# A change to a kernel

A Trainium2 kernel in raw Bass. Each change is traced through the code before it is run; then its result is given, and at the end why.

## The inputs

From the reference program:

~~~python
D_MODEL = 1024
BATCH = 1
SEQ = 512
DEPTH = 1
DEC_BATCH = 8
DEC_SEQ = 8
PAST_LEN = 2048
PAGE_SIZE = 128
N_HEADS = 8
N_KV = 2
HPG = N_HEADS // N_KV
HEAD_DIM = 64
ATTN_WIDTH = N_HEADS * HEAD_DIM
POOL_WIDTH = D_MODEL - ATTN_WIDTH
POOL_WINDOWS = (2, 4, 8, 16)
N_POOL_GROUPS = len(POOL_WINDOWS)
POOL_GROUP = POOL_WIDTH // N_POOL_GROUPS
POOL_HIST = max(POOL_WINDOWS) - 1
BLK = 64
N_SELECT = 16
WINDOW = 512
CMP_HIDDEN = 2 * HEAD_DIM
D_FF = 4 * D_MODEL
Q_BLOCK = 128
KV_WIDTH = N_KV * 2 * HEAD_DIM
PROJ_WIDTH = ATTN_WIDTH + 3 * KV_WIDTH + 3 * N_HEADS + POOL_WIDTH
SPLITS = (ATTN_WIDTH, ATTN_WIDTH + KV_WIDTH, ATTN_WIDTH + 2 * KV_WIDTH,
          ATTN_WIDTH + 3 * KV_WIDTH, ATTN_WIDTH + 3 * KV_WIDTH + 3 * N_HEADS)
BLOCKS_PER_PAGE = PAGE_SIZE // BLK
SCALE = HEAD_DIM ** -0.5
FORCE_SCORE = float(HPG + 1)
NORM_EPS = 1e-6
NEG = -1e30
kernel_name = "hymba_nsa_poolformer_decoder_step"
_drawn_inputs = setup_inputs
def setup_inputs(seed: int = 0) -> dict:
    key = jax.random.key(seed)
    ks = jax.random.split(key, 20)
    n_pages = PAST_LEN // PAGE_SIZE
    n_used = DEC_BATCH * n_pages
    n_pool = n_used + n_used // 4
    wk = min(WINDOW, PAST_LEN)
    nrm = lambda k, shape, scale=1.0: scale * jax.random.normal(k, shape, jnp.float32)
    page_table = jax.random.permutation(ks[0], n_pool)[:n_used].reshape(DEC_BATCH, n_pages).astype(jnp.int32)
    return {
        "x_prompt": nrm(ks[1], (BATCH, SEQ, D_MODEL)),
        "x_sample": nrm(ks[2], (DEC_BATCH, DEC_SEQ, D_MODEL)),
        "cache_cmp": nrm(ks[3], (DEPTH, n_pool, PAGE_SIZE, N_KV, 2, HEAD_DIM)),
        "cache_slc": nrm(ks[4], (DEPTH, n_pool, PAGE_SIZE, N_KV, 2, HEAD_DIM)),
        "state_win": nrm(ks[5], (DEPTH, DEC_BATCH, wk, N_KV, 2, HEAD_DIM)),
        "state_pool": nrm(ks[6], (DEPTH, DEC_BATCH, POOL_HIST, POOL_WIDTH)),
        "page_table": page_table,
        "g_attn": 1.0 + nrm(ks[7], (DEPTH, D_MODEL), 0.05),
        "w_in": nrm(ks[8], (DEPTH, D_MODEL, PROJ_WIDTH), D_MODEL ** -0.5),
        "cmp_pe": nrm(ks[9], (DEPTH, BLK, 2, HEAD_DIM), 0.1),
        "cmp_w1": nrm(ks[10], (DEPTH, 2, BLK, HEAD_DIM, CMP_HIDDEN), (BLK * HEAD_DIM) ** -0.5),
        "cmp_w2": nrm(ks[11], (DEPTH, 2, CMP_HIDDEN, HEAD_DIM), (2.0 / CMP_HIDDEN) ** 0.5),
        "w_pool": nrm(ks[12], (DEPTH, N_POOL_GROUPS, POOL_GROUP, POOL_GROUP), POOL_GROUP ** -0.5),
        "pool_scale": 1.0 + nrm(ks[13], (DEPTH, POOL_WIDTH), 0.1),
        "w_out": nrm(ks[14], (DEPTH, D_MODEL, D_MODEL), D_MODEL ** -0.5),
        "g_mlp": 1.0 + nrm(ks[15], (DEPTH, D_MODEL), 0.05),
        "w_up": nrm(ks[16], (DEPTH, D_MODEL, D_FF), D_MODEL ** -0.5),
        "w_down": nrm(ks[17], (DEPTH, D_FF, D_MODEL), D_FF ** -0.5),
        "g_final": 1.0 + nrm(ks[18], (D_MODEL,), 0.05),
    }
def setup_inputs(seed=0):
    import zlib
    import numpy as np
    out = dict(_drawn_inputs(seed))
    spreads = {}
    factors = {}
    for name, (base, spread) in spreads.items():
        noise = np.random.default_rng([zlib.crc32(name.encode()), seed]).standard_normal(out[name].shape)
        drawn = base * np.exp(spread * noise) if base else spread * noise
        out[name] = __import__('jax').numpy.asarray(drawn.astype(out[name].dtype))
    for name, factor in factors.items():
        out[name] = (out[name] * factor).astype(out[name].dtype)
    return out
~~~

## The kernel

This version passes the check below. Parts that the changes do not touch are left out, as marked.

~~~python
from contextlib import ExitStack
import concourse.bass as bass
from concourse import mybir
import numpy as np
ALU = mybir.AluOpType
ACT = mybir.ActivationFunctionType
AX = mybir.AxisListType
F32 = mybir.dt.float32
F32R = mybir.dt.float32r
BF16 = mybir.dt.bfloat16
I32 = mybir.dt.int32
U32 = mybir.dt.uint32
P = 128
D = 1024
KT_D = D // P
SEQ = 512
NB_SEQ = 8
DEC = 8
NS = NB_SEQ * DEC
TOK = SEQ + NS
HALF = TOK // 2
PTILES = SEQ // P
TILES = PTILES + 1
# ... lines 24 to 26 left out
HD = 64
NKV = 2
HPG = 4
# ... lines 30 to 32 left out
NBLK = PAST // BLK
# ... lines 34 to 51 left out
ROWW = GL0 + 24 - KV0
# ... lines 53 to 64 left out
def tables():
# ... lines 66 to 95 left out
    end = 64 * (np.arange(NBLK) + 1) - 1
# ... lines 97 to 101 left out
    pair = np.arange(NB_SEQ // 2)
# ... lines 103 to 121 left out
    at, out = 0, {}
# ... lines 123 to 128 left out
def view(v, *shape):
    if len(shape) == 1:
        return v
    names = "abcd"[:len(shape)]
    return v.rearrange(f"p ({' '.join(names)}) -> p {' '.join(names)}", **dict(zip(names, shape)))
LOW = KT_D * (ROWW + HPG * P)
# ... lines 135 to 140 left out
    at, out = start, {}
# ... lines 142 to 145 left out
def addresses():
    small, _ = tables()
    cw = columns(small)[1]
    core, low = stack(0, (("consts", cw), ("hT", KT_D * TOK), ("mixT", KT_D * TOK), ("small", 160), ("cols", 20),
                          ("zeros", 320), ("ones", P)))
    attention, zone = stack(low + LOW, (("rowsT", TILES * ROWW), ("qT", HPG * TOK), ("kT", 2 * TOK),
# ... lines 152 to 156 left out
    def sb(name, at, shape, dt=F32):
        return nc.alloc_sbuf_tensor_at(name, shape, dt, offset=SBUF0 + 4 * at)
    return sb
def place(nc, ctx, m):
    sb, a = placer(nc), addresses()
    small, _ = tables()
    m.ccols, cw = columns(small)
    m.consts = sb("consts", a["consts"], [P, cw])
    m.hT = sb("hT", a["hT"], [P, KT_D, TOK])
    m.mixT = sb("mixT", a["mixT"], [P, KT_D, TOK])
    m.small = sb("small", a["small"], [P, 160])
    m.cols = sb("cols", a["cols"], [P, 20])
# ... lines 169 to 174 stand in the diff
    m.banks = ctx.enter_context(nc.psum_tensor("banks", [P, 8, 512], F32))
    m.pb = [m.banks[:, i, :] for i in range(8)]
    pen = const(m, "pen").bitcast(BF16)
    m.pen_q = view(pen[:, 0:HPG * P], HPG, P)
    m.pen_k = pen[:, 512:1024]
    m.future, m.pick = view(pen[:, 1024:1280], 2, P), view(pen[:, 1280:1536], 2, P)
def place_project(nc, m):
    sb, a = placer(nc), addresses()
    low, zone = a["low"], a["zone"]
    m.x = sb("px", zone, [P, TILES, D])
    m.xh = sb("pxh", zone + 5120, [P, KT_D, TOK], F32R)
    m.xl = sb("pxl", a["mixT"], [P, KT_D, TOK], F32R)
# ... lines 187 to 190 left out
    slots = [zone + 19328] + [low + 2048 * s for s in range(3)]
# ... lines 192 to 201 left out
    m.rb = sb("prb", a["kT"], [P, TOK])
# ... lines 203 to 206 left out
def place_attention(nc, m):
    sb, a = placer(nc), addresses()
# ... lines 209 to 212 left out
    m.kT = sb("kT", a["kT"], [P, 2, TOK])
# ... lines 214 to 224 left out
    m.zone = sb("zone", a["zone"], [P, ZONE - LOW])
# ... lines 226 to 228 left out
    m.raw = [at(LOW, 2, CHUNKF), at(WORK + 5120, 2, CHUNKF)]
    m.w1 = [at(WORK + 5120 * s + 2 * CHUNKF, CHUNK_L, HID) for s in range(2)]
    z, low = a["zone"], a["low"]
# ... lines 232 to 255 left out
    m.sp = [at(w + 7744, 2720), m.rowsT[:, 0:4, :].rearrange("p a b -> p (a b)")[:, 0:2720]]
    a, n = m.ccols["pen"]
    m.skT = [m.kT[:, s, 0:SEQ] for s in range(2)] + m.spT[0:2] + [m.consts[:, a:a + 512], at(ZONE - 512, 512)]
    m.gt, m.eq = (m.qT[:, 2 * s:2 * s + 2, 0:SEQ].rearrange("p c (a b) -> p c a b", b=NBLK) for s in range(2))
def place_mlp(nc, m):
    sb, a = placer(nc), addresses()
# ... lines 262 to 274 stand in the diff
def bigconst(m, name):
    a, n = m.bcols[name]
# ... lines 277 to 283 left out
    at = (2 * n + e) * 4 + x
# ... lines 285 to 290 left out
def project(nc, m, sems, sem):
    pb = m.pb
# ... lines 293 to 302 left out
    xh_ready, xl_ready, wh_ready, wl_ready = sem("pxh_ready"), sem("pxl_ready"), sem("pwh_ready"), sem("pwl_ready")
    UNIT0 = 4
    rows_mm, ra_kept, rb_rows, unit_mm, tile_kept = (
# ... lines 306 to 310 left out
    sems.pool_kept, gate_step, idx_step = sem("pool_kept"), sem("gate_step"), sem("idx_step")
    pool_kept = sems.pool_kept
    sems.tile_kept, sems.ut_turned, sems.d_ready, sems.rows_b = tile_kept, ut_turned, d_ready, rb_rows
    sems.wl_ready, sems.states_out, sems.unit_mm = wl_ready, states_out, unit_mm
# ... lines 315 to 319 left out
    first = lambda i: 0 if i < PTILES else NS
# ... lines 321 to 328 left out
    def half(v, hf):
        return v[:, HALF * hf:HALF * hf + HALF]
    def on_sync(sp):
        sp.dma_start(m.consts[:, 0:P], m.c_small[:, 0:P]).then_inc(ident_in, 16)
# ... lines 333 to 335 left out
        for a, src in ((0, m.g_attn), (8, m.g_mlp), (16, m.pool_scale)):
            n = src.shape[1] // P
            sp.dma_start(m.colrows[a:a + n, :], src.rearrange("l (k p) -> (l k) p", p=P)).then_inc(cols_step, 16)
        wv = m.w_in_d[0].rearrange("(k p) n -> p k n", p=P)
        for c, (a, b) in enumerate(((KV0, KV0 + RA), (KV0 + RA, U0))):
# ... lines 341 to 343 left out
            if c == 0:
                sp.dma_start(m.consts[:, P:], m.c_small[:, P:]).then_inc(sems.const_in, 16)
# ... lines 346 to 354 left out
        sp.wait_ge(wl_ready, 4)
# ... lines 356 to 360 left out
        sp.wait_ge(wl_ready, UNIT0 + NU)
# ... lines 362 to 386 left out
    def on_gpsimd(pool):
# ... lines 388 to 392 left out
        pool.wait_ge(wl_ready, UNIT0 + 4)
        pool.wait_ge(sp_step, SP_TURNED)
        load_chunk(pool, m, sems, 0)
    def on_scalar(act):
        def square(i):
            act.activation(m.junk[first(i):P, :], m.x[first(i):P, i, :], ACT.Square,
                           accum_out=ss[first(i):P, i:i + 1]).then_inc(ss_ready, 1)
        def split_rows(c, h):
            act.wait_ge(rowsw_in[c][h], 16)
            act.activation(m.rows_h[c][:, 4 * h:4 * h + 4, :], m.rows_raw[c][:, 4 * h:4 * h + 4, :], ACT.Copy)\
               .then_inc(wh_ready, 1)
        def split_x(k):
            act.activation(m.xh[:, k, :], m.hT[:, k, :], ACT.Identity, scale=ga[:, k:k + 1]).then_inc(xh_ready, 1)
        def split_unit(u):
# ... lines 407 to 411 left out
            else:
                act.wait_ge(qw_in, 16)
                act.wait_ge(unit_mm, u - 3)
            act.activation(slot_unit(m.slot_h, u), raw_unit(u), ACT.Copy).then_inc(wh_ready, 1)
        def keep_rows(i):
            n, lo = rows(i), first(i)
            act.wait_ge(rows_mm, i + 1)
            src = pb[4 + i % 4]
            act.activation(m.rowsT[0:n, i, 0:KV], src[lo:P, 0:KV], ACT.Copy, scale=rstd[lo:P, i:i + 1])
            act.activation(m.rowsT[0:n, i, KV:2 * KV].rearrange("p (c g d) -> p g c d", c=2, g=NKV)[:, 0],
                           src[lo:P, KV:RA].rearrange("p (c d) -> p c d", c=2), ACT.Copy,
                           scale=rstd[lo:P, i:i + 1]).then_inc(ra_kept, 1)
# ... lines 424 to 464 left out
        for e, n in ((0, 4 * USAM), (1, 4 * USAM), (2, HIST)):
            act.wait_ge(ut_turned, e + 1)
            act.activation(m.utok[0:n, e, :], pb[5 + e][0:n, :], ACT.Copy).then_inc(ut_kept, 1)
# ... lines 468 to 473 left out
    def on_vector(dve):
# ... lines 475 to 488 left out
        def keep_rows(i):
            n, lo = rows(i), first(i)
            dve.wait_ge(rows_mm, TILES + i + 1)
            src, f = pb[4 + (TILES + i) % 4], rstd[lo:P, i:i + 1]
# ... lines 493 to 514 left out
        def mix(gi, steps):
            w = POOLW[gi]
            src, dst, other = m.uT[:, gi, :], m.pa, m.pbuf
            dve.wait_ge(tile_kept, gi + 1)
            s = 1
            while s < w:
# ... lines 521 to 525 left out
                src, dst, other = dst, other, dst
# ... lines 527 to 633 left out
    def on_tensor(pe):
        def project_rows(r):
# ... lines 636 to 643 left out
            for k in range(KT_D):
# ... lines 645 to 648 left out
                xh, xl = m.xh[:, k, t0:t0 + P], m.xl[:, k, t0:t0 + P]
                wh, wl = m.rows_h[c][:, k, :], m.rows_l[c][:, k, :]
# ... lines 651 to 654 left out
        def project_unit(u):
# ... lines 656 to 658 left out
            for k in range(KT_D):
                wh, wl = m.slot_h[u % 4][:, k, :], m.slot_l[u % 4][:, k, :]
# ... lines 661 to 666 left out
        for u in range(2 * TILES):
# ... lines 668 to 672 left out
            lo = first(i)
# ... lines 674 to 727 left out
    for hf in range(2):
# ... lines 729 to 737 left out
    pb = m.pb
# ... lines 739 to 961 left out
def prompt(nc, m, sems, sem):
    pb = m.pb
# ... lines 964 to 984 left out
    with nc.Block() as block:
# ... lines 986 to 1040 left out
            def sums(j, v):
                dve.wait_ge(scored, j * U + (v + 1))
                dve.tensor_reduce(nm(v), m.banks[:, 2 * (v % 2):2 * (v % 2) + 2, 0:width(v)], AX.X, ALU.min)\
                   .then_inc(smax, 1)
# ... lines 1045 to 1112 left out
        def _(pe):
            def scores(j, v):
                i, w = tile(v), width(v)
                bank = lambda g: pb[2 * (v % 2) + g]
# ... lines 1117 to 1130 left out
            def turn(j, v):
# ... lines 1132 to 1136 left out
                for g in range(2):
                    for k in range(n):
                        to = 64 * (n * g + k)
                        for h in range(2):
                            half = slice(64 * h, 64 * h + 64)
# ... lines 1142 to 1144 left out
            def values(j, u):
# ... lines 1146 to 1152 left out
                for k in range(i + 1):
                    for g in range(2):
                        last = pe.matmul(out(g), values_at(m, k, br)[:, HD * g:HD * g + HD],
                                         m.cpT[u % 2][:, :, 64 * ((i + 1) * g + k):64 * ((i + 1) * g + k) + 64],
                                         start=(br == 0 and k == 0), stop=False,
                                         skip_group_check=True)
# ... lines 1159 to 1191 left out
def sample(nc, m, sems, sem, ending):
    pb = m.pb
# ... lines 1194 to 1218 left out
    UN = 2 * X
# ... lines 1220 to 1228 left out
    def pack(eng, n, u):
# ... lines 1230 to 1237 left out
        dst = m.kst[(UN * n + u) % 3].rearrange("p (q g d) -> p q g d", g=NKV, d=HD)
        src = m.slot[2 * (n % 2) + e][:, x].rearrange("p q (g k) -> p q g k", g=NKV)[:, :, :, 0:HD]
# ... lines 1240 to 1336 left out
    def on_vector(dve):
# ... lines 1338 to 1384 left out
            dve.tensor_tensor(m.eq, m.eq, bigconst(m, "before").rearrange("p (c a b) -> p c a b", c=2, b=NBLK),
                              ALU.mult).then_inc(sel_step, 1)
# ... lines 1387 to 1412 left out
        for n in range(NPAIR + 1):
            if n < NPAIR:
# ... lines 1415 to 1420 left out
                dve.tensor_tensor_reduce(m.sp[n % 2][:, WIN0:WIN0 + WINDOW], bigconst(m, "s_win"), pb[4][:, :],
                                         1.0, -3e38, ALU.add, ALU.max, mx(n)[:, 5:6]).then_inc(win_summed, 1)
                for x in range(4):
# ... lines 1424 to 1426 left out
                    dve.tensor_tensor_reduce(m.sp[n % 2][:, a:a + 512], m.sp[n % 2][:, a:a + 512], pb[x][:, :],
                                             1.0, -3e38, ALU.add, ALU.max, mx(n)[:, x:x + 1]).then_inc(summed, 1)
# ... lines 1429 to 1447 left out
    def on_tensor(pe):
# ... lines 1449 to 1520 left out
        def values(n, i):
# ... lines 1522 to 1529 left out
            def out(e, g, r):
                return pb[4][rows_of(e, g), HD * r:HD * r + HD]
# ... lines 1532 to 1539 left out
            if i == X:
                for br in range(2):
                    for e, g in tiles:
                        pe.matmul(out(e, g, br), probs(m.spX[0:NS, :], P * br, e, g),
                                  values_at(m, PTILES, br, NS)[:, HD * g:HD * g + HD], start=False, stop=False,
                                  skip_group_check=True, tile_position=(0, 64 * e + 32 * g))
                for e, g in tiles:
                    last = pe.matmul(out(e, g, 2), probs(m.spX[0:NBLK, :], 2 * P, e, g),
                                     m.vc[:, 2 * n + e, HD * g:HD * g + HD], start=False, stop=True,
                                     skip_group_check=True, tile_position=(0, 64 * e + 32 * g))
# ... lines 1550 to 1577 left out
def load_w_out(eng, m, done, s, a, b):
    dst = m.raw_w[s][:, :, a:b]
    src = m.w_out[0][:, 512 * s + a:512 * s + b]
    for g in range(2):
        eng.dma_start(dst[HD * g:HD * g + HD, 0:HPG, :],
                      src[256 * g:256 * g + 256, :].rearrange("(j d) n -> d j n", d=HD)).then_inc(done, 16)
    eng.dma_start(dst[:, HPG:KT_D, :], src[512:D, :].rearrange("(k p) n -> p k n", p=P)).then_inc(done, 16)
def mlp(nc, m, sems, sem, ending):
    pb = m.pb
    ident = const(m, "ident")
    gf_in = sem("gf_in")
    xh_ready, xl_ready, wh_ready, wl_ready = sem("xh_ready"), sem("xl_ready"), sem("wh_ready"), sem("wl_ready")
    unit_mm, kept = sem("unit_mm"), sem("kept")
    sq_ready, sq_added, ssq_mm, var_ready, std_ready, rb_ready = (
        sem("sq_ready"), sem("sq_added"), sem("ssq_mm"), sem("m_var"), sem("m_std"), sem("rb_ready"))
    a_ready, ah_ready, al_ready = sem("a_ready"), sem("ah_ready"), sem("al_ready")
# ... lines 1594 to 1599 stand in the diff
    yv = lambda p: (m.small[:, 34:37], m.small[:, 32:34])[p]
    factor = lambda i: m.small[first(i):P, 32 + i:33 + i]
    first = lambda i: 0 if i < PTILES else NS
    tile = lambda i: slice(P * i, P * i + P) if i < PTILES else slice(TOK - P, TOK)
    W0 = 48
# ... lines 1605 to 1610 stand in the diff
    part_out = lambda p, r: pb[2 * (r % 2) + p][:, 0:(TOK - 2 * P, 2 * P)[p]]
    half = lambda v, hf: v[:, HALF * hf:HALF * hf + HALF]
    sqsum = m.relu[0]
    def wcols(t, k):
# ... lines 1615 to 1620 stand in the diff
        act.activation(wcols(m.wh, i), raw_cols(i), ACT.Copy).then_inc(wh_ready, 1)
    def split_low(dve, i, base):
        dve.wait_ge(wh_ready, base + (i + 1))
        dve.tensor_tensor(wcols(m.wl, i), raw_cols(i), wcols(m.wh, i).bitcast(F32), ALU.subtract)\
           .then_inc(wl_ready, 1)
    def low_mix(dve, c):
        k = MIX_ORDER[c]
        dve.wait_ge(xh_ready, c + 1)
        dve.tensor_tensor(m.xl[:, k, :], m.mixT[:, k, :], m.xh[:, k, :].bitcast(F32), ALU.subtract)\
           .then_inc(xl_ready, 1)
    def product(pe, i, k, xh, xl, first, end):
        w = (wcols(m.wh, i)[:, k, :], wcols(m.wl, i)[:, k, :])
        for part, (wi, x) in enumerate(((0, xh), (0, xl), (1, xh))):
            for hf in range(2):
                last = pe.matmul(out(i, hf), w[wi], half(x[:, k, :], hf), start=first and part == 0,
                                 stop=end and part == 2)
        return last
    def mix_scalar(act):
        for k in MIX_ORDER[:4]:
            act.activation(m.xh[:, k, :], m.mixT[:, k, :], ACT.Copy).then_inc(xh_ready, 1)
# ... lines 1641 to 1643 left out
    def early_scalar(act):
        act.wait_ge(sems.first_in, 48)
        act.activation(wcols(m.wh, 0), raw_cols(0), ACT.Copy).then_inc(wh_ready, 1)
    def early_vector(dve):
        split_low(dve, 0, 0)
    def early_tensor(pe):
        pe.wait_ge(wl_ready, 1)
        for c in range(4):
            pe.wait_ge(xl_ready, c + 1)
            product(pe, 0, MIX_ORDER[c], m.xh, m.xl, c == 0, False)
    ending.mix_scalar, ending.mix_vector = mix_scalar, mix_vector
    ending.scalar, ending.vector, ending.tensor = early_scalar, early_vector, early_tensor
    def on_sync(sp):
# ... lines 1657 to 1676 stand in the diff
                sp.dma_start(m.o_yp[0, P * i:P * i + P, :], m.y[:, i, :]).then_inc(y_out, 16)
            else:
# ... lines 1679 to 1681 left out
    def on_gpsimd(pool):
        for n in range(1, KT_D - 1):
            pool.wait_ge(sq_ready, n + 1)
# ... lines 1685 to 1690 stand in the diff
                if n > 1:
                    pool.wait_ge(sq_added, (KT_D - 2) * (p + 1) + n - 1)
                pool.tensor_tensor(sqsum[:, cols], sqsum[:, cols], m.sq[n % 2][:, cols], ALU.add)\
                    .then_inc(sq_added, 1)
    def on_scalar(act):
        def split(i, base=0, loaded=W0):
            split_high(act, i, loaded)
        act.wait_ge(ending.o_kept, NB_SEQ // 2)
        for k in MIX_ORDER[4:]:
            act.activation(m.xh[:, k, :], m.mixT[:, k, :], ACT.Copy).then_inc(xh_ready, 1)
        act.wait_ge(sems.ring_in[0], W0)
        split(1)
        split(2)
# ... lines 1704 to 1728 stand in the diff
                act.wait_ge(sq_added, (KT_D - 2) * (p + 1) + k - 2)
            cols = PARTS[p][1]
            act.activation((m.sq[k % 2] if k else sqsum)[:, cols], m.hT[:, k, cols], ACT.Square).then_inc(sq_ready, 1)
# ... lines 1732 to 1734 left out
        def scale(p, i):
            act.wait_ge(y_norm, 3 * p + Y_RSTD)
# ... lines 1737 to 1751 stand in the diff
                root(0)
            if i == 18:
                scale(0, 3)
        root(1)
        scale(1, 1)
    def on_vector(dve):
        def split(i, base=0):
            split_low(dve, i, base)
        for c in range(4, KT_D):
# ... lines 1761 to 1800 stand in the diff
            dve.wait_ge(y_turned, KT_D * p + k + 1)
            g = m.gfin[:, P * k:P * k + P]
            a, b = ((2, 4), (0, 2))[p]
            last = dve.tensor_tensor(m.y[:, a:b, P * k:P * k + P],
                                     pb[4 + 2 * (k % 2)][:, P * a:P * b].rearrange("p (i d) -> p i d", i=b - a),
                                     g.unsqueeze(1).broadcast_to([P, b - a, P]), ALU.mult)
# ... lines 1807 to 1809 left out
        def variance(p):
            a, b = ((2, 5), (0, 2))[p]
            dve.wait_ge(y_ssq, p + 1)
            dve.tensor_scalar(yv(p), pb[SSQ[p]][:, a:b], 1.0 / D, EPS, ALU.mult, ALU.add).then_inc(y_norm, 1)
# ... lines 1814 to 1816 left out
        def scale(p, i):
            dve.wait_ge(y_norm, 3 * p + Y_RSTD)
            dve.wait_ge(y_kept, KT_D * (p + 1))
# ... lines 1820 to 1841 stand in the diff
                variance(0)
            if i == 17:
                inverse(0)
            if i == 18:
                scale(0, 2)
            if i == 19:
                scale(0, 4)
# ... lines 1849 to 1851 left out
        scale(1, 0)
    def on_tensor(pe):
        for n in range(FIRST):
            pe.wait_ge(wl_ready, n + 1)
            if n >= 2:
                pe.wait_ge(kept, n - 1)
            for c, k in enumerate(MIX_ORDER):
                if n == 0 and c < 4:
                    continue
                if n == 0:
                    pe.wait_ge(xl_ready, c + 1)
                last = product(pe, n, k, m.xh, m.xl, c == 0, c == KT_D - 1)
            last.then_inc(unit_mm, 1)
        pe.wait_ge(sq_added, KT_D - 2)
        for hf in range(2):
            pe.matmul(pb[6 + hf][:, 0:HALF], m.ones[:, :], half(sqsum, hf), start=True, stop=False)
        pe.wait_ge(sq_ready, KT_D)
        for hf in range(2):
# ... lines 1870 to 1891 stand in the diff
                    between()
                if p == 0 and k == 0:
                    pe.wait_ge(al_ready, (NQ - 1) * 8 + kk + 1)
                wh, wl = wcols(m.wh, k)[:, kk, :], wcols(m.wl, k)[:, kk, :]
                for part, (w, x) in enumerate(((wh, m.ah), (wh, m.al), (wl, m.ah))):
                    last = pe.matmul(part_out(p, k), w, x[:, kk, cols], start=kk == 0 and part == 0,
                                     stop=kk == KT_D - 1 and part == 2)
            last.then_inc(unit_mm, 1)
        def turn(p, k):
            pe.wait_ge(kept, LAST + 8 * (p + 1) + k + 1)
# ... lines 1902 to 1907 left out
        def early_squares(p):
# ... lines 1909 to 1911 left out
            for i in PARTS[p][0]:
                pe.matmul(ssq[:, i:i + 1], sqsum[:, tile(i)], m.ones[:, 0:1], start=False, stop=False,
                          skip_group_check=True)
        def last_squares(p):
            pe.wait_ge(sq_ready, KT_D * (p + 2))
            for i in PARTS[p][0]:
                last = pe.matmul(pb[SSQ[p]][:, i:i + 1], m.sq[(KT_D - 1) % 2][:, tile(i)], m.ones[:, 0:1],
                                 start=False, stop=True, skip_group_check=True)
            last.then_inc(y_ssq, 1)
        def finish_first():
            turn(0, KT_D - 1)
# ... lines 1923 to 1935 stand in the diff
                          finish_first if (p, k) == (1, 0) else None)
# ... lines 1937 to 1941 left out
INPUTS = ["x_prompt", "x_sample", "cache_cmp", "cache_slc", "state_win", "state_pool", "page_table", "g_attn", "w_in",
          "cmp_pe", "cmp_w1", "cmp_w2", "w_pool", "pool_scale", "w_out", "g_mlp", "w_up", "w_down", "g_final"]
OUTPUTS = [("o_yp", (1, SEQ, D)), ("o_ys", (NB_SEQ, DEC, D)),
# ... lines 1945 to 1970 left out
def build(nc, m):
    with ExitStack() as ctx:
        place(nc, ctx, m)
        def sem(name):
            return ctx.enter_context(nc.semaphore(name))
        sems = Mem()
        sems.const_in, sems.wpool_in, sems.w2_in = sem("const_in"), sem("wpool_in"), sem("w2_in")
        sems.cleared = sem("cleared")
        sems.raw_in = [sem("raw_in0"), sem("raw_in1")]
        sems.slc_in = [[sem(f"slc_in{q}_{x}") for x in range(4)] for q in range(2)]
        sems.win_in = [sem("win_in0"), sem("win_in1")]
        sems.ring_in, sems.first_in = [sem("ring_in0"), sem("ring_in1")], sem("first_in")
# ... lines 1983 to 1985 left out
        sems.w1_in = [sem("w1_in0"), sem("w1_in1")]
# ... lines 1987 to 1991 left out
        last = mlp(nc, m, sems, sem, ending)
# ... lines 1993 to 2012 left out
~~~

## The check

Each version is built for the chip and then run in the instruction-level simulator with its race detector on. The run must end, and the outputs must be finite and agree with the reference within bounds. A version can fail by a data race, a semaphore race, a deadlock, NaN or inf, wrong values, a read of memory that it has not written, or a refusal by the build. The simulator fills memory that was never written with NaN and refuses most reads of bytes that still belong to an earlier tile. The race detector takes semaphore waits and drains, with what follows from them, as order. Queue order serves between TensorE's matmuls and transposes, except in the row-tile case below; on another engine it does not order a compute instruction's write after an earlier compute instruction's read, whatever the distance. It also counts as data races, when nothing orders them, two engines on one PSUM bank and 32-partition quadrant, reads included; two matmuls from different row tiles of one tiling mode into one bank and quadrant; and two Pool instructions in which different Q7 cores both read or both write the same 16 partitions, the cores being counted from each operand's start partition. A wait on an engine's compute instruction covers its earlier compute instructions. Most reads of SBUF or PSUM bytes last written under another tensor's name are refused, padding included.

## Change 1, to the kernel above

~~~diff
--- before.py
+++ after.py
@@ -169,6 +169,7 @@
     m.zeros = sb("zeros", a["zeros"], [1, 640], BF16)
     m.ones = sb("ones", a["ones"], [P, P])
     m.low = sb("low", a["low"], [P, LOW])
+    m.low_at = a["low"]
     m.raw_w = [view(m.low[:, 4096 * s:4096 * s + 4096], KT_D, 512) for s in range(2)]
     m.gfin = m.low[:, 8192:8192 + D]
     m.sq = [m.low[:, 9216 + TOK * s:9216 + TOK * (s + 1)] for s in range(2)]
@@ -262,13 +263,27 @@
     first, zone = a["rowsT"], a["zone"]
     work = zone + WORK - LOW
     m.xh, m.xl = sb("xh", a["qT"] - 4 * TOK, [P, KT_D, TOK], F32R), sb("xl", work + 1152, [P, KT_D, TOK], F32R)
-    slots = ((work + 7744, work + 8768), (first + 8312, zone + 9216), (work, work + 5760), (a["kT"], a["kT"] + 1024))
+    slots = ((work + 7744, work + 8768), (first + 8312, zone + 9216), (work, first), (a["kT"], a["kT"] + 1024))
     m.wh = [sb(f"wh{r}", at, [P, KT_D * P], F32R) for r, (at, _) in enumerate(slots)]
     m.wl = [sb(f"wl{r}", at, [P, KT_D * P], F32R) for r, (_, at) in enumerate(slots)]
     m.ah, m.al = sb("ah", zone, [P, KT_D, TOK], F32R), sb("al", zone + 4608, [P, KT_D, TOK], F32R)
     m.relu, m.act = [m.mixT[:, s, :] for s in range(2)], [m.mixT[:, 2 + s, :] for s in range(2)]
     m.var, m.rb = m.mixT[:, 4, :], m.mixT[:, 5, :]
-    m.y = sb("y", first, [P, TILES, D])
+    m.y = sb("y", first + 1024, [P, TILES, D])
+    spare, n = work + 5760, 4 * HALF
+    more = [m.low_at + 4096 + n * e for e in range(3)] + [spare, work + 9792, a["consts"] + P]
+    parts = [v.rearrange("p k t -> p (k t)")[:, n * e:n * e + n].rearrange("p (k t) -> p k t", k=4)
+             for v in (m.xh, m.xl) for e in range(4)]
+    parts += [sb(f"xop{e}", at, [P, 4, HALF], F32R)[:, :, :] for e, at in enumerate(more)]
+    m.xop_h, m.xop_l = parts[0:14:2], parts[1:14:2]
+    m.sums = [sb(f"wsum{e}", at, [P, 4, P])[:, :, :] for e, at in
+              enumerate((spare + n, a["consts"] + P + n, first + 1024, m.low_at + 4096 + 3 * n))]
+    m.xs, m.xt = sb("xs", zone, [P, 4, 4, HALF]), sb("xt", zone + 4 * n, [P, 4, 4, HALF])
+    blocks = [v for pair in zip(m.wh, m.wl) for v in pair][:7]
+    m.wop_h = [v[:, 0:512].rearrange("p (k n) -> p k n", k=4) for v in blocks]
+    m.wop_l = [v[:, 512:1024].rearrange("p (k n) -> p k n", k=4) for v in blocks]
+    m.raw_p = [view(m.low[:, 2048 * e:2048 * e + 2048], KT_D, 2 * P) for e in range(2)]
+    m.first_m = m.mixT[:, 6:8, :].rearrange("p a t -> p (a t)")
 def const(m, name):
     a, n = m.ccols[name]
     return m.consts[:, a:a + n]
@@ -1594,6 +1609,14 @@
     y_turned, y_kept, y_ssq, y_norm = sem("y_turned"), sem("y_kept"), sem("y_ssq"), sem("y_norm")
     y_done = [sem("y_done_dve"), sem("y_done_act")]
     Y_VAR, Y_STD, Y_RSTD = 1, 2, 3
+    c_kept, u_read, s_ready = sem("m_c_kept"), sem("m_u_read"), sem("m_s_ready")
+    XS22, XS21, XHI = 12, 17, (13, 18, 19, 20, 21, 22, 23)
+    XS1, T1, T2, XLO, T3, T4 = 10, 11, 12, 13, 5, 6
+    J = 7
+    PER_Q, PAIRS = 36, 4
+    SUM_OF = {4: 0, 1: 1, 3: 2, 6: 3}
+    BANK = (0, 1, 0, 1, 2, 1, 2)
+    temps = [m.first_m[:, HALF * e:HALF * e + HALF] for e in range(4)]
     PARTS = (((2, 3, 4), slice(2 * P, TOK)), ((0, 1), slice(0, 2 * P)))
     y_out = sem("y_out")
     g_mlp = m.cols[:, 8:16]
@@ -1605,6 +1628,7 @@
     NQ, UQ = 4, 16
     FIRST = KT_D
     LAST = FIRST + (NQ - 1) * UQ
+    LAST_W = FIRST + (NQ - 1) * PER_Q
     SSQ = (0, 2)
     MIX_ORDER = [4, 5, 6, 7, 0, 1, 2, 3]
     out = lambda r, hf: pb[2 * (r % 2) + hf][:, 0:HALF]
@@ -1615,6 +1639,43 @@
         return t[k % 4].rearrange("p (k n) -> p k n", k=KT_D)
     def raw_cols(n):
         return m.raw_w[(n // 4) % 2][:, :, P * (n % 4):P * (n % 4) + P]
+    def block(t, a, h):
+        return t[:, 4 * h:4 * h + 4, P * (1 - a):P * (2 - a)]
+    def operand(p, j):
+        raw = m.raw_p[p % 2]
+        if j in SUM_OF:
+            return m.sums[SUM_OF[j]]
+        return {0: block(raw, 0, 0), 2: block(raw, 0, 1), 5: block(raw, 1, 1)}[j]
+    def loaded_tile(q, t):
+        return W0 + 16 * (t // 2 + 1) + q * 64
+    def hi(act, q, p, j, first=False):
+        act.wait_ge(unit_mm, q * PER_Q + (5 + j // 2 if p == 0 else FIRST + J * (p - 1) + j + 1))
+        if j in SUM_OF:
+            act.wait_ge(s_ready, q * 16 + (4 * p + SUM_OF[j] + 1 + 2 * (not first)))
+        else:
+            act.wait_ge(sems.ring_in[p % 2], loaded_tile(q, p))
+        act.activation(m.wop_h[j], operand(p, j), ACT.Copy, scale=-1.0 if j == 5 else 1.0).then_inc(wh_ready, 1)
+    def lo(dve, q, p, j):
+        dve.wait_ge(wh_ready, q * PER_Q + (FIRST + J * p + j + 1))
+        if j == 5:
+            dve.scalar_tensor_tensor(out=m.wop_l[j], in0=operand(p, j), scalar=-1.0, in1=m.wop_h[j].bitcast(F32),
+                                     op0=ALU.mult, op1=ALU.subtract).then_inc(wl_ready, 1)
+        else:
+            dve.tensor_tensor(m.wop_l[j], operand(p, j), m.wop_h[j].bitcast(F32), ALU.subtract).then_inc(wl_ready, 1)
+    def down_cols(i):
+        return m.raw_p[(i // 2) % 2][:, :, P * (i % 2):P * (i % 2) + P]
+    def down_high(act, q, i):
+        if i < 4:
+            act.wait_ge(unit_mm, q * PER_Q + (FIRST + J * (PAIRS - 1) + (2, 4, 6, 7)[i]))
+        else:
+            act.wait_ge(unit_mm, q * PER_Q + (FIRST + J * PAIRS + i - 3))
+        if i % 2 == 0:
+            act.wait_ge(sems.ring_in[(i // 2) % 2], loaded_tile(q, PAIRS + i // 2))
+        act.activation(wcols(m.wh, i), down_cols(i), ACT.Copy).then_inc(wh_ready, 1)
+    def down_low(dve, q, i):
+        dve.wait_ge(wh_ready, q * PER_Q + (FIRST + J * PAIRS + i + 1))
+        dve.tensor_tensor(wcols(m.wl, i), down_cols(i), wcols(m.wh, i).bitcast(F32), ALU.subtract)\
+           .then_inc(wl_ready, 1)
     def split_high(act, i, loaded):
         if i % 4 == 0:
             act.wait_ge(sems.ring_in[(i // 4) % 2], loaded + 16 * (i // 8))
@@ -1657,20 +1718,18 @@
         sp.wait_ge(wl_ready, 2)
         load_w_out(sp, m, sems.ring_in[1], 1, 0, 512)
         sp.dma_start(m.gfin, m.g_final.rearrange("(o d) -> o d", o=1).broadcast_to([P, D])).then_inc(gf_in, 16)
-        for q in range(NQ):
-            for down in range(2):
-                for s in range(2):
-                    t = 2 + 4 * q + 2 * down + s
-                    sp.wait_ge(wl_ready, 4 * (t - 1))
-                    if down:
-                        src = m.w_down[0][1024 * q:1024 * q + 1024, 512 * s:512 * s + 512]
-                    else:
-                        src = m.w_up[0][:, 1024 * q + 512 * s:1024 * q + 512 * s + 512]
-                    sp.dma_start(m.raw_w[s], src.rearrange("(k p) n -> p k n", p=P)).then_inc(sems.ring_in[s], 16)
-        for s in range(2):
-            sp.wait_ge(wl_ready, LAST + 16 - 4 * (1 - s))
-            sp.dma_start(m.raw_w[s], m.w_down[0][1024 * (NQ - 1):1024 * NQ, 512 * s:512 * s + 512]
-                         .rearrange("(k p) n -> p k n", p=P)).then_inc(sems.ring_in[s], 16)
+        def end(t):
+            q, at = (t // 8, t % 8) if t < 8 * NQ else (NQ - 1, t - 8 * (NQ - 1))
+            return FIRST + PER_Q * q + (J * (at + 1) if at < PAIRS else J * PAIRS + 2 * (at - PAIRS + 1))
+        for t in range(8 * NQ + 4):
+            q, at = (t // 8, t % 8) if t < 8 * NQ else (NQ - 1, t - 8 * (NQ - 1))
+            sp.wait_ge(wl_ready, end(t - 2) if t >= 2 else 4)
+            if at < PAIRS:
+                src = m.w_up[0][:, 1024 * q + 256 * at:1024 * q + 256 * at + 256]
+            else:
+                d = (at - PAIRS) % 4
+                src = m.w_down[0][1024 * q:1024 * q + 1024, 256 * d:256 * d + 256]
+            sp.dma_start(m.raw_p[t % 2], src.rearrange("(k p) n -> p k n", p=P)).then_inc(sems.ring_in[t % 2], 16)
         for i, done, count in ((2, 0, 1), (3, 1, 1), (4, 0, 2), (0, 0, 3), (1, 1, 2)):
             sp.wait_ge(y_done[done], count)
             if i < PTILES:
@@ -1685,6 +1744,35 @@
             if n > 1:
                 pool.wait_ge(sq_added, n - 1)
             pool.tensor_tensor(sqsum, sqsum, m.sq[n % 2], ALU.add).then_inc(sq_added, 1)
+        def sums(q, p):
+            t, raw = q * PAIRS + p, m.raw_p[p % 2]
+            done = 4 * t + 2 * (t > 0)
+            a11, a12, a21, a22 = (block(raw, 0, 0), block(raw, 0, 1), block(raw, 1, 0), block(raw, 1, 1))
+            s1, s2, s3, s4 = m.sums
+            def free(j):
+                if t:
+                    at = t - 1
+                    pool.wait_ge(wl_ready, FIRST + PER_Q * (at // PAIRS) + J * (at % PAIRS) + j + 1)
+            pool.wait_ge(sems.ring_in[p % 2], loaded_tile(q, p))
+            free(4)
+            pool.tensor_tensor(s1, a21, a22, ALU.add).then_inc(s_ready, 1)
+            pool.wait_ge(s_ready, done + 1)
+            pool.tensor_tensor(s2, s1, a11, ALU.subtract).then_inc(s_ready, 1)
+            pool.tensor_tensor(s3, a11, a21, ALU.subtract).then_inc(s_ready, 1)
+            free(6)
+            if t == 0:
+                pool.wait_ge(wl_ready, FIRST)
+            pool.wait_ge(s_ready, done + 2)
+            pool.tensor_tensor(s4, a12, s2, ALU.subtract).then_inc(s_ready, 1)
+        sums(0, 0)
+        pool.wait_ge(xh_ready, XS22)
+        pool.wait_ge(xl_ready, XS1)
+        pool.tensor_tensor(m.xt[:, 2], m.xs[:, 3], m.xs[:, 1], ALU.subtract).then_inc(s_ready, 1)
+        pool.wait_ge(xh_ready, XS21)
+        pool.wait_ge(xl_ready, T2)
+        pool.tensor_tensor(m.xt[:, 3], m.xt[:, 1], m.xs[:, 2], ALU.subtract).then_inc(s_ready, 1)
+        for t in range(1, NQ * PAIRS):
+            sums(t // PAIRS, t % PAIRS)
         for p, (_, cols) in enumerate(PARTS):
             for n in range(1, KT_D - 1):
                 pool.wait_ge(sq_ready, KT_D * (p + 1) + n + 1)
@@ -1704,25 +1792,70 @@
         for n in range(FIRST):
             if n:
                 act.wait_ge(unit_mm, n)
-            split(n + 3)
+            if n + 3 < FIRST:
+                split(n + 3)
             act.wait_ge(kept, n + 1)
             if n >= 3:
                 act.wait_ge(sq_added, n - 2)
             act.activation(m.sq[n % 2] if n else sqsum, m.hT[:, n, :], ACT.Square).then_inc(sq_ready, 1)
-        for k in range(KT_D):
-            act.activation(m.xh[:, k, :], m.hT[:, k, :], ACT.Identity, scale=g_mlp[:, k:k + 1])\
+            if n == 5:
+                hi(act, 0, 0, 0, True)
+        for k in range(4, KT_D):
+            act.activation(m.xs[:, 3, k - 4, :], half(m.hT[:, k, :], 1), ACT.Identity, scale=g_mlp[:, k:k + 1])\
                .then_inc(xh_ready, 1)
+        act.wait_ge(xl_ready, XS1 - 1)
+        act.activation(m.xop_h[0], m.xs[:, 0], ACT.Copy).then_inc(xh_ready, 1)
+        for k in range(4, KT_D):
+            act.activation(m.xs[:, 2, k - 4, :], half(m.hT[:, k, :], 0), ACT.Identity, scale=g_mlp[:, k:k + 1])\
+               .then_inc(xh_ready, 1)
+        hi(act, 0, 0, 1, True)
+        act.wait_ge(xl_ready, T2)
+        act.activation(m.xop_h[1], m.xt[:, 1], ACT.Copy).then_inc(xh_ready, 1)
+        hi(act, 0, 0, 2, True)
+        act.wait_ge(xh_ready, XS21)
+        act.activation(m.xop_h[2], m.xs[:, 2], ACT.Copy).then_inc(xh_ready, 1)
         act.wait_ge(var_ready, 1)
         act.activation(m.rb, m.var, ACT.Sqrt).then_inc(std_ready, 1)
+        hi(act, 0, 0, 3, True)
+        act.wait_ge(s_ready, T3)
+        act.activation(m.xop_h[3], m.xt[:, 2], ACT.Copy).then_inc(xh_ready, 1)
+        hi(act, 0, 0, 4, True)
+        act.activation(m.xop_h[4], m.xt[:, 0], ACT.Copy).then_inc(xh_ready, 1)
+        hi(act, 0, 0, 5, True)
+        act.wait_ge(s_ready, T4)
+        act.activation(m.xop_h[5], m.xt[:, 3], ACT.Copy).then_inc(xh_ready, 1)
+        act.activation(m.xop_h[6], m.xs[:, 3], ACT.Copy).then_inc(xh_ready, 1)
         def activate(q, i):
             n, f = q * UQ + (FIRST + i), q * 8 + i
             act.wait_ge(kept, n + 1)
             act.activation(m.act[i % 2], m.relu[i % 2], ACT.Square).then_inc(a_ready, 1)
             act.wait_ge(a_ready, f + 1)
             act.activation(m.ah[:, i, :], m.act[i % 2], ACT.Copy).then_inc(ah_ready, 1)
-        def split_next(q, i):
-            act.wait_ge(unit_mm, q * UQ + (FIRST + i))
-            split(i + 3, q * UQ + FIRST, q * 32 + (W0 + 16))
+        def up(q, p):
+            if p == 0:
+                hi(act, q, 0, 6)
+            else:
+                activate(q, 2 * p - 2)
+            act.wait_ge(unit_mm, q * PER_Q + (FIRST + J * p + 1))
+            if p >= 2:
+                act.wait_ge(kept, q * UQ + (FIRST + 2 * p - 2))
+            act.activation(temps[p % 2], pb[3 * (p % 2)][:, 0:HALF], ACT.Copy).then_inc(c_kept, 1)
+            if p:
+                activate(q, 2 * p - 1)
+            if p < PAIRS - 1:
+                for j in range(J):
+                    hi(act, q, p + 1, j)
+            else:
+                for i in range(3):
+                    down_high(act, q, i)
+        def down(q, i, more):
+            if i < 2:
+                activate(q, 6 + i)
+            if i + 3 < 8 or more == "pass":
+                down_high(act, q, i + 3)
+            if more == "next" and i >= 5:
+                for j in range(2 * (i - 5), 2 * (i - 5) + 2):
+                    hi(act, q + 1, 0, j)
         def square(p, k):
             act.wait_ge(kept, LAST + 8 * (p + 1) + k + 1)
             if k >= 3:
@@ -1737,15 +1870,14 @@
             act.wait_ge(y_kept, KT_D * (p + 1))
             act.activation(m.y[:, i, :], m.y[:, i, :], ACT.Copy, scale=factor(i)).then_inc(y_done[1], 1)
         with act.Fori(0, NQ - 1) as q:
-            for i in range(UQ):
-                if i < 8:
-                    activate(q, i)
-                split_next(q, i)
-        for i in range(UQ + 8):
-            if i < 8:
-                activate(NQ - 1, i)
-            if i + 3 < UQ + 8:
-                split_next(NQ - 1, i)
+            for p in range(PAIRS):
+                up(q, p)
+            for i in range(8):
+                down(q, i, "next")
+        for p in range(PAIRS):
+            up(NQ - 1, p)
+        for i in range(8, UQ + 8):
+            down(NQ - 1, i - 8, "pass" if i + 3 < UQ + 8 else "")
             if i >= 8:
                 square((i - 8) // 8, i % 8)
             if i == 17:
@@ -1761,40 +1893,107 @@
             low_mix(dve, c)
         split(1)
         for n in range(FIRST):
-            split(n + 2)
+            if n + 2 < FIRST:
+                split(n + 2)
             dve.wait_ge(unit_mm, n + 1)
             for hf in range(2):
                 last = dve.tensor_tensor(half(m.hT[:, n, :], hf), out(n, hf), half(m.hT[:, n, :], hf), ALU.add)
             last.then_inc(kept, 1)
-        for n in range(FIRST):
-            dve.wait_ge(xh_ready, KT_D + n + 1)
-            dve.scalar_tensor_tensor(out=m.xl[:, n, :], in0=m.hT[:, n, :], scalar=g_mlp[:, n:n + 1],
-                                     in1=m.xh[:, n, :].bitcast(F32), op0=ALU.mult, op1=ALU.subtract)\
+            if n == 6:
+                lo(dve, 0, 0, 0)
+        gains = lambda h: g_mlp[:, 4 * h:4 * h + 4].unsqueeze(2).broadcast_to([P, 4, HALF])
+        dve.wait_ge(kept, FIRST)
+        for e in range(2):
+            dve.tensor_tensor(m.xs[:, e], m.hT[:, 0:4, HALF * e:HALF * e + HALF], gains(0), ALU.mult)\
                .then_inc(xl_ready, 1)
+        dve.wait_ge(xl_ready, XS1)
+        dve.tensor_tensor(m.xt[:, 0], m.xs[:, 1], m.xs[:, 0], ALU.subtract).then_inc(xl_ready, 1)
+        def low_x(j, x):
+            dve.wait_ge(xh_ready, XHI[j])
+            dve.tensor_tensor(m.xop_l[j], x, m.xop_h[j].bitcast(F32), ALU.subtract).then_inc(xl_ready, 1)
+        dve.wait_ge(xl_ready, T1)
+        dve.wait_ge(xh_ready, XS22)
+        dve.tensor_tensor(m.xt[:, 1], m.xs[:, 3], m.xt[:, 0], ALU.subtract).then_inc(xl_ready, 1)
+        low_x(0, m.xs[:, 0])
+        lo(dve, 0, 0, 1)
+        dve.wait_ge(xl_ready, T2)
+        low_x(1, m.xt[:, 1])
+        lo(dve, 0, 0, 2)
+        low_x(2, m.xs[:, 2])
         dve.wait_ge(ssq_mm, 1)
         for hf in range(2):
             last = dve.tensor_scalar(half(m.var, hf), pb[6 + hf][:, 0:HALF], 1.0 / D, EPS, ALU.mult, ALU.add)
         last.then_inc(var_ready, 1)
+        lo(dve, 0, 0, 3)
+        low_x(3, m.xt[:, 2])
         dve.wait_ge(std_ready, 1)
         dve.reciprocal(m.rb, m.rb).then_inc(rb_ready, 1)
+        lo(dve, 0, 0, 4)
+        low_x(4, m.xt[:, 0])
+        lo(dve, 0, 0, 5)
+        low_x(5, m.xt[:, 3])
+        low_x(6, m.xs[:, 3])
         dve.wait_ge(rb_ready, 1)
-        def unit(q, i):
-            dve.wait_ge(unit_mm, q * UQ + (FIRST + i) + 1)
-            for hf in range(2):
-                if i < 8:
-                    op = dve.scalar_tensor_tensor(out=half(m.relu[i % 2], hf), in0=out(i, hf), scalar=0.0,
-                                                  in1=half(m.rb, hf), op0=ALU.max, op1=ALU.mult)
-                else:
-                    h = half(m.hT[:, i - 8, :], hf)
-                    op = dve.tensor_tensor(h, out(i, hf), h, ALU.add)
-            op.then_inc(kept, 1)
         def low_act(q, i):
             dve.wait_ge(ah_ready, q * 8 + (i + 1))
             dve.tensor_tensor(m.al[:, i, :], m.act[i % 2], m.ah[:, i, :].bitcast(F32), ALU.subtract)\
                .then_inc(al_ready, 1)
+        def up(q, p):
+            bank = [pb[3 * (p % 2) + e][:, 0:HALF] for e in range(3)]
+            c1, u2, u3 = temps[p % 2], temps[2], temps[3]
+            rb0, rb1 = half(m.rb, 0), half(m.rb, 1)
+            even, odd = m.relu
+            ready = lambda j: dve.wait_ge(unit_mm, q * PER_Q + (FIRST + J * p + j + 1))
+            def relu(dst, src, rb):
+                return dve.scalar_tensor_tensor(out=dst, in0=src, scalar=0.0, in1=rb, op0=ALU.max, op1=ALU.mult)
+            def ahead(*js):
+                for j in js:
+                    if p < PAIRS - 1:
+                        lo(dve, q, p + 1, j)
+            if p:
+                low_act(q, 2 * p - 2)
+                low_act(q, 2 * p - 1)
+            ready(1)
+            dve.wait_ge(c_kept, q * PAIRS + (p + 1))
+            dve.tensor_tensor(u2, bank[1], c1, ALU.add).then_inc(u_read, 1)
+            if p == 0:
+                lo(dve, q, 0, 6)
+            ahead(0)
+            ready(2)
+            relu(half(odd, 0), bank[0], rb0)
+            ahead(1)
+            ready(3)
+            dve.tensor_tensor(u3, bank[1], c1, ALU.add).then_inc(u_read, 1)
+            ahead(2)
+            ready(4)
+            dve.wait_ge(u_read, q * 20 + (5 * p + 2))
+            dve.tensor_tensor(half(even, 1), bank[2], u3, ALU.add).then_inc(u_read, 1)
+            dve.wait_ge(u_read, q * 20 + (5 * p + 3))
+            relu(half(even, 1), half(even, 1), rb1)
+            ahead(3)
+            if p == PAIRS - 1:
+                down_low(dve, q, 0)
+            ready(5)
+            dve.tensor_tensor(half(even, 0), bank[1], c1, ALU.add).then_inc(u_read, 1)
+            dve.wait_ge(u_read, q * 20 + (5 * p + 4))
+            relu(half(even, 0), half(even, 0), rb0).then_inc(kept, 1)
+            ahead(4, 5)
+            if p == PAIRS - 1:
+                down_low(dve, q, 1)
+            ready(6)
+            dve.tensor_tensor(half(odd, 1), bank[2], u2, ALU.add).then_inc(u_read, 1)
+            dve.wait_ge(u_read, q * 20 + (5 * p + 5))
+            relu(half(odd, 1), half(odd, 1), rb1).then_inc(kept, 1)
+            ahead(6)
+        def down_unit(q, i):
+            dve.wait_ge(unit_mm, q * PER_Q + (FIRST + J * PAIRS + i + 1))
+            for hf in range(2):
+                h = half(m.hT[:, i, :], hf)
+                op = dve.tensor_tensor(h, out(i, hf), h, ALU.add)
+            op.then_inc(kept, 1)
         def part_unit(p, k):
             cols = PARTS[p][1]
-            dve.wait_ge(unit_mm, LAST + 8 * (p + 1) + k + 1)
+            dve.wait_ge(unit_mm, LAST_W + J * PAIRS + 8 * p + k + 1)
             h = m.hT[:, k, cols]
             dve.tensor_tensor(h, part_out(p, k), h, ALU.add).then_inc(kept, 1)
         def keep_turned(p, k):
@@ -1820,22 +2019,27 @@
             dve.tensor_scalar(m.y[first(i):P, i, :], m.y[first(i):P, i, :], factor(i), None, ALU.mult)\
                .then_inc(y_done[0], 1)
         with dve.Fori(0, NQ - 1) as q:
-            for i in range(UQ):
-                unit(q, i)
-                split(i + 2, q * UQ + FIRST)
-                if i < 8:
-                    low_act(q, i)
+            for p in range(PAIRS):
+                up(q, p)
+            for i in range(8):
+                if i < 2:
+                    low_act(q, 6 + i)
+                if i + 2 < 8:
+                    down_low(dve, q, i + 2)
+                down_unit(q, i)
+                if i >= 5:
+                    for j in range(2 * (i - 5), 2 * (i - 5) + 2):
+                        lo(dve, q + 1, 0, j)
         dve.wait_ge(gf_in, 16)
-        for i in range(UQ + 8):
+        for p in range(PAIRS):
+            up(NQ - 1, p)
+        for i in range(8, UQ + 8):
             p, k = (i - 8) // 8, i % 8
-            if i < 8:
-                unit(NQ - 1, i)
-            else:
-                part_unit(p, k)
+            if i < 10:
+                low_act(NQ - 1, i - 2)
             if i + 2 < UQ + 8:
-                split(i + 2, LAST)
-            if i < 8:
-                low_act(NQ - 1, i)
+                down_low(dve, NQ - 1, i - 6)
+            part_unit(p, k)
             if i >= 9:
                 keep_turned((i - 9) // 8, (i - 9) % 8)
             if i == 16:
@@ -1870,22 +2074,43 @@
             last = pe.matmul(pb[6 + hf][:, 0:HALF], m.ones[:, :], half(m.sq[(KT_D - 1) % 2], hf), start=False,
                              stop=True)
         last.then_inc(ssq_mm, 1)
-        def unit(q, s, r, down, first_use, between=None):
-            n = q * UQ + s * 4 + (FIRST + 8 * down + r)
-            pe.wait_ge(wl_ready, n + 1)
-            pe.wait_ge(kept, n - 1)
+        def up(q, p, first=False):
+            s = 3 * (p % 2)
+            if p:
+                pe.wait_ge(kept, q * UQ + (FIRST + 2 * p - 2))
+            else:
+                pe.wait_ge(kept, q * UQ + (FIRST - 1))
+            for j in range(J):
+                pe.wait_ge(wl_ready, q * PER_Q + (FIRST + J * p + j + 1))
+                if first:
+                    pe.wait_ge(xl_ready, XLO + j)
+                if j == 2:
+                    pe.wait_ge(c_kept, q * PAIRS + (p + 1))
+                if j == 3:
+                    pe.wait_ge(u_read, q * 20 + (5 * p + 1))
+                if j == 4 and p == 0:
+                    pe.wait_ge(kept, q * UQ + FIRST)
+                if j == 5:
+                    pe.wait_ge(u_read, q * 20 + (5 * p + 2))
+                if j == 6:
+                    pe.wait_ge(u_read, q * 20 + (5 * p + 3))
+                for k in range(4):
+                    for part, (w, x) in enumerate(((m.wop_h, m.xop_h), (m.wop_h, m.xop_l), (m.wop_l, m.xop_h))):
+                        last = pe.matmul(pb[s + BANK[j]][:, 0:HALF], w[j][:, k, :], x[j][:, k, :],
+                                         start=j in (0, 1, 4) and k == 0 and part == 0, stop=k == 3 and part == 2,
+                                         skip_group_check=True)
+                last.then_inc(unit_mm, 1)
+        def unit(q, s, r):
+            pe.wait_ge(wl_ready, q * PER_Q + s * 4 + (FIRST + J * PAIRS + r + 1))
+            pe.wait_ge(kept, q * UQ + s * 4 + (FIRST + 7 + r))
             for k in range(KT_D):
-                if k == 4 and between:
-                    between()
-                if first_use and not down:
-                    pe.wait_ge(xl_ready, KT_D + k + 1)
-                if first_use and down:
+                if r == 0:
                     pe.wait_ge(al_ready, q * 8 + (k + 1))
-                last = product(pe, r, k, m.ah if down else m.xh, m.al if down else m.xl, k == 0, k == KT_D - 1)
+                last = product(pe, r, k, m.ah, m.al, k == 0, k == KT_D - 1)
             last.then_inc(unit_mm, 1)
         def part_unit(p, k, between=None):
             n, cols = LAST + 8 * (p + 1) + k, PARTS[p][1]
-            pe.wait_ge(wl_ready, n + 1)
+            pe.wait_ge(wl_ready, LAST_W + J * PAIRS + 8 * p + k + 1)
             pe.wait_ge(kept, n - 1)
             for kk in range(KT_D):
                 if kk == 4 + 2 * (k == KT_D - 1) and between:
@@ -1923,13 +2148,13 @@
             early_squares(0)
             last_squares(0)
         with pe.Fori(0, NQ - 1) as q:
-            for down in range(2):
-                with pe.Fori(0, 2) as s:
-                    for r in range(4):
-                        unit(q, s, r, down, r == 0)
-        with pe.Fori(0, 2) as s:
-            for r in range(4):
-                unit(NQ - 1, s, r, 0, r == 0)
+            for p in range(PAIRS):
+                up(q, p, p == 0)
+            with pe.Fori(0, 2) as s:
+                for r in range(4):
+                    unit(q, s, r)
+        for p in range(PAIRS):
+            up(NQ - 1, p)
         for p in range(2):
             for k in range(KT_D):
                 part_unit(p, k, (lambda: early_squares(1)) if (p, k) == (1, KT_D - 1) else
~~~

### Trace

1. Hunks in order.
- place: `m.low_at`.
- place_mlp: `wl[2]` moves to `first`, `m.y` to `first+1024`. New `xop_h/xop_l`, `sums`, `xs/xt`, `wop_h/wop_l`, `raw_p`, `first_m`.
- mlp: semaphores `c_kept`, `u_read`, `s_ready`; PER_Q=36; helpers `hi`, `lo`, `down_high`, `down_low`.
- SP: 36 tiles of 256 columns replace the 512-column loads, on `ring_in[t % 2]`.
- Pool: weight sums and T3, T4.
- ACT, DVE, PE: seven products per 256 output columns, PSUM sets 0-2 and 3-5; down units as before with new counts.

2. Algebra. Blocks: a11 = columns 128:256, k 0:4; xs = B11, B12, B21, B22. s1=A21+A22, s2=s1-A11, s3=A11-A21, s4=A12-s2; xt = B12-B11, B22-T1, B22-B12, T2-B21. Products j=0..6: A11·B11, s2·T2, A12·B21, s3·T3, s1·T1, -A22·T4, s4·B22. Bank 0 ends as C11. Bank 1 with c1 gives U2, then U3, then C21. U3+P5 gives C22, and P5+P3+U2 gives C12. `odd` takes columns 128:256, which is a=0. The Winograd scheme is right.

3. Accumulation flags. start is on j=0,1,4, the first use of banks 0, 1, 2; j=2,3,5,6 add without it. The Trainium skill's PSUM page says such matmuls add where the bit is set, and only 288 columns per bank are in use. Sound.

4. Bank order. j=2 waits `c_kept`, j=3 `u_read` 5p+1, j=5 5p+2, j=6 5p+3. DVE's first read of bank 0 follows its own `c_kept` wait, so ACT and DVE are apart. Up p=2 waits kept 8+2, so p=0 is drained. For q=1, p=0 waits kept 23, and j=4 (bank 2) waits 24, after down unit 7. Down r=0 waits kept 15 on banks 0,1, which set 3-5 does not touch; r=1 waits 16. Closed.

5. Counts. wl_ready, wh_ready and unit_mm: 8, then 28+8=36 per q; kept 16 per q. s_ready: sums(0,0) gives 1..4, T3=5, T4=6; t=1 starts from 4+2=6, and `hi` for p=1, j=4 waits 4+0+1+2=7. xh_ready: 8, 12, 13, 17, 18..23. xl_ready: 8, 10, 11, 12, then 13+j. They all agree.

6. Weight slots. j=0,1 take slot 0 (last used by unit 4): wait 5. j=6 takes wh[3]: wait 8. In the next q: 36+5=41, which is down unit 4 finished. `down_high` i=0..3 waits for products 2, 4, 6, 7, the users of each slot. Fine.

7. Space. n=1152. low+4096+3456=7552, s4 ends at 8064, below gfin at 8192. spare+1152+512=work+7424, below work+7744. work+9792 follows wl[0]. s3 ends at first+1536, below xh at first+1656. xs and xt fill zone 0..9216, below wl[1]. s4's bytes lie in raw_w[1], and `if t == 0: pool.wait_ge(wl_ready, FIRST)` covers that. The width of consts is left out.

8. ah over xs: ACT writes ah after kept; PE's products waited xl_ready XLO+j, which covers low_x, and ACT's T4 wait covers Pool's reads. In-place DVE steps wait on `u_read`. `temps` is rewritten only after kept, or after unit_mm behind PE's kept wait. u2's next write follows DVE's own wait for 5p+5.

9. Tile refills. For t>=2, `sp.wait_ge(wl_ready, end(t - 2))`: the previous tile of that parity has been read, so every wait on its semaphore value is past. Last: t=35 waits end(33), and down_high 15 needs `loaded_tile(3, 11)`, satisfied by t=35. But t=0 and t=1 wait only `else 4`. Which increments are then in flight?

10. t=0 on ring_in[0]: wl_ready 4 needs split(1), which ACT issues behind `act.wait_ge(sems.ring_in[0], W0)`. That wait is past, so it is ordered.

11. t=1 on ring_in[1]. Just before, `load_w_out(sp, m, sems.ring_in[1], 1, 0, 512)` issues three DMAs, 48 in all. The waiter is `split_high(act, 4, W0)`: `act.wait_ge(sems.ring_in[1], 48)`. Does wl_ready 4 imply that wait has passed?
- wl_ready 4 comes from split_low(3), run by DVE at n=1; it waits wh_ready 4, i.e. ACT's split(3) at n=0.
- ACT's split(4) is at n=1, after split(3), behind unit_mm 1. Nothing in units 0..3 reads raw_w[1] or waits on ring_in[1].
- So SP may issue t=1's DMA (`then_inc(sems.ring_in[1], 16)`) while the w_out DMAs are still in flight and ACT has not passed its wait for 48.

12. Could the sync queue order them? The Trainium skill's DMA page says completion is not FIFO per issuing engine, and warns that DMAs in flight sharing one semaphore can fill each other's count. So 48 can be met by two of the w_out loads plus t=1, or by partial increments, and ACT's split(4) could read raw_w[1] before it has landed. The removed loop had t=3 (s=1) wait wl_ready 8, which follows the splits of units 4..7 and hence ACT's wait. That order went with the loop.

13. Does another wait close it? The gfin DMA uses its own semaphore. The SP lines between the w_out load and t=1 are printed in full and hold only `sp.wait_ge(wl_ready, 4)`. Pool waits on ring_in[0] in sums(0,0) and nowhere here on ring_in[1]. The bytes of t=1, low 2048:4096, belong to units 2 and 3, already split, so the write itself is safe; only the counting is not.

14. Progress. ACT up(0) splits p=1 after each product; DVE `ahead` follows, and PE p=1 gets j=0 before `low_act` of tile 1 is needed. Pool's free(4) and free(6) wait on earlier splits. No cycle appears.

15. Weighing. Arithmetic, banks, slots and progress hold. The one fault is the wait for 48 on ring_in[1], which t=1's increments can also meet. It is missing on every schedule as an order and comes early in the MLP. The forecast is a semaphore race. The remaining doubt is whether the detector treats DMAs of one queue as ordered.

Verdict before the run: it fails with a semaphore race (chance of passing: 24 in 100).

### Result

The version failed with a semaphore race.

~~~text
SemaphoreRace: Activation (I-5292) waits for semaphore $117 ring_in1 >= 48, which can be met by SP (I-4629) (incremented it to 16), SP (I-4630) (incremented it to 32), SP (I-4631) (incremented it to 48) and also by SP (I-4630) (incremented it to 32), SP (I-4631) (incremented it to 48), SP (I-4636) (incremented it to 64): on hardware the wait may pass after either.
~~~

## Trying a fix

Steps 11 and 12 found this: I-5292 is `split_high` at i=4; I-4629, I-4630 and I-4631 are the three `load_w_out` DMAs, and I-4636 is tile t=1. `wl_ready` 5 comes after that wait, so t=1 needs 5 instead of 4.

~~~diff
--- before.py
+++ after.py
@@ -1724,5 +1724,5 @@
         for t in range(8 * NQ + 4):
             q, at = (t // 8, t % 8) if t < 8 * NQ else (NQ - 1, t - 8 * (NQ - 1))
-            sp.wait_ge(wl_ready, end(t - 2) if t >= 2 else 4)
+            sp.wait_ge(wl_ready, end(t - 2) if t >= 2 else 4 + t)
             if at < PAIRS:
                 src = m.w_up[0][:, 1024 * q + 256 * at:1024 * q + 256 * at + 256]
~~~

The fifth `wl_ready` increment follows `wh_ready` 5, which ACT gives after its wait for 48, so t=1 is ordered behind it. Tile 0 keeps its count of 4. Unit 4's split needs neither of these tiles, so no cycle arises, and no total changes. Later refills already follow the readers of their parity. The remaining risk is a fault in the left-out layout or in the new products that this message hid. Chance of passing: 83 in 100.

The patched version deadlocked.

~~~text
DeadlockException: Deadlock detected!
simulate(): machine quiescent with 19 timeline(s) still parked — deadlock:
  Core 0: DVE waits for PE, PE waits for DVE.
  The program has branches, so an instruction said to be still to come may never run.
  Core 0: DVE is stuck at I-6545 (TensorTensor, kernel.py:1992): unit_mm (Sem201) is 36 and must be >= 37. PE I-8271 (Matmult, kernel.py:2099) adds 1 on each pass of its loop, and PE is stuck in that loop at I-8830; 75 more instructions would add to it.
  Core 0: PE is stuck at I-8830 (Matmult, kernel
~~~

### A second try, on top of the first

The race no longer shows; a deadlock shows. DVE wants `unit_mm` 37: `down_unit(0, 0)`, 8 + 28 + 0 + 1. The line on what PE lacks is cut. Recounted, `unit` at r=0 waits `al_ready` up to 8, but only `low_act(q, 7)` gives the eighth, and the change put it at i=1, behind `down_unit(q, 0)`. Likely that is I-8830's wait. The last pass has the same cycle through `part_unit(0, 0)`, and ACT closes another: `square(0, 0)` waits for that unit's `kept` before `activate(3, 7)` at i=9. So both values must be made before the first down unit, on DVE and on ACT, in the loop and in the tail. Moving PE's wait would let it read `al` unwritten.

~~~diff
--- before.py
+++ after.py
@@ -1850,6 +1850,7 @@
                     down_high(act, q, i)
         def down(q, i, more):
-            if i < 2:
-                activate(q, 6 + i)
+            if i == 0:
+                activate(q, 6)
+                activate(q, 7)
             if i + 3 < 8 or more == "pass":
                 down_high(act, q, i + 3)
@@ -2023,6 +2024,7 @@
                 up(q, p)
             for i in range(8):
-                if i < 2:
-                    low_act(q, 6 + i)
+                if i == 0:
+                    low_act(q, 6)
+                    low_act(q, 7)
                 if i + 2 < 8:
                     down_low(dve, q, i + 2)
@@ -2036,6 +2038,7 @@
         for i in range(8, UQ + 8):
             p, k = (i - 8) // 8, i % 8
-            if i < 10:
-                low_act(NQ - 1, i - 2)
+            if i == 8:
+                low_act(NQ - 1, 6)
+                low_act(NQ - 1, 7)
             if i + 2 < UQ + 8:
                 down_low(dve, NQ - 1, i - 6)
~~~

`activate(q, 7)` needs `kept` 16q + 16, which `up(q, 3)` gives without any down unit, so `al_ready` reaches 8q + 8 before DVE waits for one. All totals stay. The `act` buffers were read by tiles 4 and 5 before that count. Later splits and the prefetch of the next q recount without a cycle. The risk is a race or wrong value in the later passes and the tail, which no run has reached yet. Chance of passing: 74 in 100.

The patched version passed the check.

The run confirms that the wait for 48 and the down-unit cycles are cured together, with the race detector on; the version was not run on a chip. No run tested the ACT, loop or tail hunk alone, so none is proven needed by itself. By the code, ACT in the loop already issued `activate(q, 7)` before any wait on a down unit; its hunk breaks a cycle only in the tail, at `square(0, 0)`. Nothing of the change is taken back. t=1's load starts one split later, and tile 7's activation and low part now precede `down_high` of i=3 and `down_low` of i=2.

## Why change 1 failed

The message's rule is that a wait must not be satisfiable by different sets of increments. Before the change, the loop's first load on `ring_in[1]` (t=3) waited for `wl_ready` 8, which needs split 4 and so a passed wait.

A chip could be harmed. The Trainium skill's DMA page says that in-flight DMAs sharing a semaphore can fill each other's count, with stale data seen on trn2. Here ACT could split w_out bytes that have not landed.

The second fault has its own rule: an engine must issue every piece that it makes for a unit before it waits on that unit's result. Before the change, tiles 6 and 7 were activated and split before DVE waited for the first down unit.

The trace in hindsight. The forecast was right. Steps 11 and 12 decided it. The first message settles step 15's doubt for this wait: the increments of these DMAs of one queue are not taken as ordered.

Step 14 is false: "No cycle appears." The run of the first try hung in q=0 at the first down unit. Step 15 is false too in "progress hold" and "The one fault".

Step 9 is loose in "down_high 15 needs `loaded_tile(3, 11)`": i=15 reads that tile, but only even i waits, so i=14 makes the wait, for 336.

Step 13 is false in saying that low 2048:4096 belongs to units 2 and 3. `raw_w[0]` is laid out as 8 rows of 512 columns, so those words are k 4 to 7 of units 0 to 3. Its conclusion that the write is safe stands, since `wl_ready` 4 means that all four are split.

Step 7 left the width of consts open. The patched version passed with that layout unchanged.

To carry over. When a load loop is re-tiled onto a semaphore that earlier loads still use, check for each semaphore that the first new DMA is issued only after the old wait has passed or the old full count has been seen. Also check that every operand piece a unit waits for is issued, on each engine that helps to make it, before that engine waits on the unit.
